# A change to a kernel

A Trainium2 kernel in Tile for eight cores. Each change is traced through the code before it is run; then its result is given, and at the end why.

## The inputs

From the reference program:

~~~python
D_MODEL = 1024
BATCH = 1
SEQ = 512
DEPTH = 1
RET_HEADS = 4
RET_DK = 256
RET_DV = 512
RET_QK = RET_HEADS * RET_DK
RET_V = RET_HEADS * RET_DV
RET_CHUNK = 128
ROPE_BASE = 10000.0
LRU_WIDTH = 1536
LRU_BLOCKS = 8
LRU_BLOCK = LRU_WIDTH // LRU_BLOCKS
CONV_WIDTH = 4
LRU_C = 8.0
N_GROUPS = 4
EXPERTS_PER_GROUP = 8
N_EXPERTS = N_GROUPS * EXPERTS_PER_GROUP
TOP_K = 2
D_EXPERT = 512
MOE_ROWS = 128
IN_WIDTHS = (RET_QK, RET_QK, RET_V, RET_V, LRU_WIDTH, LRU_WIDTH, 2 * D_MODEL)
LN_EPS = 1e-5
DEEPNORM_ALPHA = (2.0 * DEPTH) ** 0.25
DEEPNORM_BETA = (8.0 * DEPTH) ** -0.25
kernel_name = 'hybrid_retention_rglru_hmoe_deepnorm'
~~~

The reference program's inputs, by name, type and shape, before any split over the cores:

~~~text
x: bfloat16 [1, 512, 1024]
w_in: bfloat16 [1, 1024, 11264]
b_merge: bfloat16 [1, 2048]
conv_w: bfloat16 [1, 4, 1536]
conv_b: bfloat16 [1, 1536]
w_rg_r: bfloat16 [1, 8, 192, 192]
b_rg_r: bfloat16 [1, 1536]
w_rg_i: bfloat16 [1, 8, 192, 192]
b_rg_i: bfloat16 [1, 1536]
lru_lambda: bfloat16 [1, 1536]
w_ret_o: bfloat16 [1, 2048, 1024]
w_lru_o: bfloat16 [1, 1536, 1024]
w_out: bfloat16 [1, 1024, 1024]
ln1_g: bfloat16 [1, 1024]
ln1_b: bfloat16 [1, 1024]
w_group: bfloat16 [1, 1024, 4]
b_group: bfloat16 [1, 4]
w_exp_router: bfloat16 [1, 1024, 32]
b_exp_router: bfloat16 [1, 32]
w_e_gate: bfloat16 [1, 32, 1024, 512]
w_e_up: bfloat16 [1, 32, 1024, 512]
w_e_down: bfloat16 [1, 32, 512, 1024]
ln2_g: bfloat16 [1, 1024]
ln2_b: bfloat16 [1, 1024]
~~~

## The kernel

This version passes the check below. Parts that the changes do not touch are left out, as marked.

~~~python
import numpy as np
import ml_dtypes
import concourse.bass as bass
from concourse import mybir
from concourse.libnrt import CoreAddress, logical_to_physical_core_id
from concourse.replica_groups import get_dma_mask_from_physical
A = mybir.AluOpType
AF = mybir.ActivationFunctionType
F32 = mybir.dt.float32
BF = mybir.dt.bfloat16
U32 = mybir.dt.uint32
X = mybir.AxisListType.X
AX = ("core_a", "core_b", "hbm")
GROUPS = [list(range(8))]
ALPHA = 2.0 ** 0.25
EPS = 1e-5
CAP = 64
FIVE = [mybir.EngineType.PE, mybir.EngineType.Activation, mybir.EngineType.DVE, mybir.EngineType.Pool, mybir.EngineType.SP]
GELU = AF.Gelu_apprx_tanh
def input_shard_spec():
    return {
        "w_e_gate": (None, AX, None, None),
# ... lines 23 to 33 left out
    }
def _decay():
    half = 128
    inv = 10000.0 ** (-np.arange(half, dtype=np.float64) / half)
    n = np.arange(512, dtype=np.float64)
    ang = (np.arange(512, dtype=np.float32)[None, :] * inv.astype(np.float32)[:, None]).astype(np.float64)
    cos, sin = np.cos(ang), np.sin(ang)
    lg = [np.log1p(-(2.0 ** (-5.0 - h))) for h in range(4)]
    return n, cos, sin, lg
def _own_queries(b):
    t = np.arange(512)
    return t[(t // 8) % 2 == b]
def _q_tables():
    n, cos, sin, lg = _decay()
    out = np.zeros((8, 128, 2, 256))
    for c in range(8):
        up = np.exp(lg[c // 2] * n)[None, :]
        own = _own_queries(c % 2)
        out[c, :, 0], out[c, :, 1] = (cos * up)[:, own], (sin * up)[:, own]
    return out.astype(ml_dtypes.bfloat16)
def _k_tables():
    n, cos, sin, lg = _decay()
    out = np.zeros((4, 128, 2, 512))
    for h in range(4):
        dn = np.exp(-lg[h] * n)[None, :] / 16.0
        out[h, :, 0], out[h, :, 1] = cos * dn, sin * dn
    return out.astype(ml_dtypes.bfloat16)
def _mask_tables():
    m = np.arange(128)
    out = np.zeros((2, 128, 64))
    for b in range(2):
        out[b] = m[:, None] <= _own_queries(b)[:64][None, :]
    return out.astype(ml_dtypes.bfloat16)
def _consts_bf():
    p = np.arange(128)
    ident = np.eye(128)
# ... lines 70 to 80 left out
    return np.concatenate(parts, axis=1).astype(ml_dtypes.bfloat16)
def _consts_f32():
    p = np.arange(128)
    avg = (p[:, None] % 64 == p[None, :] % 64) * 0.5
# ... lines 85 to 94 left out
    return np.concatenate([np.eye(128), avg, avg4, res.reshape(128, 128), iota32, sgn], axis=1).astype(ml_dtypes.bfloat16)
def _consts_rows():
    p = np.arange(128)
    out = np.zeros((4, 256))
    for q in range(4):
        out[q, 0:128] = p // 32 == q
        out[q, 128:256] = p // 64 == q
    return out.astype(ml_dtypes.bfloat16)
def kernel(tc, ins, outs):
    nc = tc.nc
    pe, ve, ac, gp, sy = nc.tensor, nc.vector, nc.scalar, nc.gpsimd, nc.sync
    out = outs[0]
    qt_d = nc.inline_tensor(_q_tables(), name="q_tabs")
    kt_d = nc.inline_tensor(_k_tables(), name="k_tabs")
# ... lines 109 to 113 left out
    pid = sy.partition_id()
    head = pid // 2
    gpid = gp.partition_id()
    w_in = ins["w_in"][0].rearrange("(c p) n -> p c n", p=128)
    x_d = ins["x"][0]
    from contextlib import ExitStack
    with ExitStack() as st:
        cp = st.enter_context(tc.sbuf_pool(name="const", bufs=1))
        wp = st.enter_context(tc.sbuf_pool(name="wts", bufs=1))
        ps = st.enter_context(tc.psum_pool(name="ps", bufs=8))
        def bank(dt=F32, w=512, name="ps"):
            return ps.tile([128, w], dt, name=name, tag="ps")
        SD = mybir.DependencyInfo(mybir.DependencyClass.Sync, mybir.DependencyReason.DATA)
        ND = mybir.DependencyInfo(mybir.DependencyClass.NoSync, mybir.DependencyReason.DATA)
        def after(inst, ref):
            tc.add_manual_dep(inst.ins, ref.ins.name, SD)
        rows = cp.tile([10, 192], BF, name="rows")
        for i, nm in ((7, "lru_lambda"), (5, "b_rg_r"), (6, "b_rg_i")):
# ... lines 132 to 135 left out
        idt = cp.tile([128, 128], BF, name="idt")
        sy.dma_start(out=idt[:], in_=cb_d[:, 0:128])
        ident = idt[:]
        ap_ = st.enter_context(tc.sbuf_pool(name="act", bufs=1))
        xs = ap_.tile([128, 4, 1024], BF, name="xs", tag="T8a")
        for k in range(4):
            sy.dma_start(out=xs[:, k, :], in_=x_d[128 * k : 128 * k + 128, :])
        wl = wp.tile([128, 8, 512], BF, name="wl", tag="E5")
        sy.dma_start(out=wl[:, :, 0:256], in_=w_in[:, :, bass.ds(6144 + 192 * pid, 256)])
        sy.dma_start(out=wl[:, :, 256:512], in_=w_in[:, :, bass.ds(7680 + 192 * pid, 256)])
        wqk = wp.tile([128, 2, 8, 256], BF, name="wqk", tag="W0")
        wv = wp.tile([128, 8, 512], BF, name="wv", tag="W1")
        wg = wp.tile([128, 8, 512], BF, name="wg", tag="W2")
        wmt = wp.tile([128, 2, 8, 256], BF, name="wmt", tag="W3")
        wq, wk, wm = wqk[:, 0], wqk[:, 1], wmt[:, 0]
        tb = wmt[:, 1].rearrange("p a b -> p (a b)")
        kt = tb[:, 0:1024].rearrange("p (a n) -> p a n", a=2)
        qt = tb[:, 1024:1536].rearrange("p (a n) -> p a n", a=2)
        cmask = tb[:, 1536:1600]
        sy.dma_start(out=wm, in_=w_in[:, :, bass.ds(9216 + 256 * pid, 256)])
        sy.dma_start(out=wk, in_=w_in[:, :, bass.ds(1024 + 256 * head, 256)])
        wrg = wp.tile([128, 2, 192], BF, name="wrg")
        wrg1 = wp.tile([128, 2, 192], BF, name="wrg1")
        gp.memset(wrg1[64:128], 0.0)
        for a, nm in enumerate(("w_rg_r", "w_rg_i")):
            sy.dma_start(out=wrg[:, a, :], in_=ins[nm][0, 0, 0:128, :])
            sy.dma_start(out=wrg1[0:64, a, :], in_=ins[nm][0, 0, 128:192, :])
        sy.dma_start(out=kt, in_=kt_d[bass.ds(head, 1), :, :, :].rearrange("o p a n -> p (o a) n"))
        sy.dma_start(out=qt, in_=qt_d[bass.ds(pid, 1), :, :, :].rearrange("o p a n -> p (o a) n"))
        sy.dma_start(out=cmask, in_=mt_d[bass.ds(pid % 2, 1), :, :].rearrange("o p n -> p (o n)"))
        sy.dma_start(out=wq, in_=w_in[:, :, bass.ds(256 * head, 256)])
        sy.dma_start(out=wv[:], in_=w_in[:, :, bass.ds(2048 + 512 * head, 512)])
        sy.dma_start(out=wg[:], in_=w_in[:, :, bass.ds(4096 + 512 * head, 512)])
        wlo = wp.tile([128, 1024], BF, name="wlo")
        wlo1 = wp.tile([128, 1024], BF, name="wlo1")
        gp.memset(wlo1[64:128], 0.0)
        sy.dma_start(out=wlo[:], in_=ins["w_lru_o"][0, 0:128, :])
        sy.dma_start(out=wlo1[0:64], in_=ins["w_lru_o"][0, 128:192, :])
        cbt = cp.tile([128, 688], BF, name="cbt")
        sy.dma_start(out=cbt[:], in_=cb_d[:, 128:816])
# ... lines 176 to 182 left out
        wro = wp.tile([128, 4, 1024], BF, name="wro")
        sy.dma_start(out=wro[:], in_=ins["w_ret_o"][0].rearrange("(h t p) n -> h p t n", h=4, p=128)[bass.ds(head, 1)].rearrange("o p t n -> p (o t) n"))
        xo = cp.tile([128, 512], BF, name="xo")
# ... lines 186 to 189 left out
        wo_ = [wp.tile([128, 4, 1024], BF, name=f"wo{i}", tag=f"W{4 + i}") for i in range(2)]
        cf = cp.tile([128, 128 * 4 + 35], F32, name="cf")
        cfb = ap_.tile([128, 128 * 4 + 35], BF, name="cfb", tag="tg")
        sy.dma_start(out=cfb[:], in_=cf_d[:, :])
        gp.tensor_copy(out=cf[:], in_=cfb[:])
        gp.tensor_scalar(out=cf[:, 384:512], in0=cfb[:, 384:512], scalar1=ALPHA, scalar2=None, op0=A.mult)
        lnp = cp.tile([128, 2, 512], BF, name="lnp")
        lnq = cp.tile([128, 2, 256], BF, name="lnq")
# ... lines 198 to 205 left out
        wrt = cp.tile([128, 8, 36], BF, name="wrt")
        gp.dma_start(out=wrt[:, :, 0:4], in_=ins["w_group"][0].rearrange("(c p) n -> p c n", p=128))
        gp.dma_start(out=wrt[:, :, 4:36], in_=ins["w_exp_router"][0].rearrange("(c p) n -> p c n", p=128))
        rbias = cp.tile([64, 36], BF, name="rbias")
        gp.dma_start(out=rbias[:, 0:4], in_=ins["b_group"][0, :].partition_broadcast(64))
        gp.dma_start(out=rbias[:, 4:36], in_=ins["b_exp_router"][0, :].partition_broadcast(64))
        gbr = cp.tile([16, 128], BF, name="gbr")
        for a, nm in enumerate(("ln1_g", "ln1_b")):
            gp.dma_start(out=gbr[8 * a : 8 * a + 8, :], in_=ins[nm][0].rearrange("(c p) -> c p", p=128))
        eid = cp.tile([128, 4], F32, name="eid")
        sy.dma_start(out=eid[:], in_=ei_d[bass.ds(pid, 1), :, :].rearrange("o p e -> p (o e)"))
        wexp, wdma = {}, []
        srcs = {"g": "w_e_gate", "u": "w_e_up", "d": "w_e_down"}
        order = [("g", 0), ("u", 0), ("g", 1), ("u", 1), ("g", 2), ("u", 2), ("g", 3), ("u", 3), ("d", 0), ("d", 1), ("d", 2), ("d", 3)]
        def load_expert(i, ref=None, cs=slice(None)):
            nm, e = order[i]
            if (nm, e) not in wexp:
                wexp[nm, e] = wp.tile(
                    [128, 8, 512] if nm != "d" else [128, 4, 1024], BF, name=f"e{nm}{e}", tag=f"E{i}" if i < 6 else f"W{i - 6}"
                )
            w_ = wexp[nm, e]
            d_ = sy.dma_start(out=w_[:, cs, :], in_=ins[srcs[nm]][0, e].rearrange("(c p) n -> p c n", p=128)[:, cs, :])
            if len(wdma) >= 2:
                after(d_, wdma[-2])
            if ref is not None:
                after(d_, ref)
            wdma.append(d_)
        for i in range(3):
            load_expert(i)
        ioe = cp.tile([128, 64, 16], BF, name="ioe")
        gp.tensor_copy(out=ioe[:], in_=iota.unsqueeze(2).to_broadcast([128, 64, 16]))
        wz = cp.tile([128, 512], BF, name="wz")
        ve.memset(wz[:], 0.0)
        def warm(n, behind=None):
            p_ = bank()
            for i in range(n):
                m_ = pe.matmul(p_[:], lhsT=wz[:, 0:128], rhs=wz[:], start=True, stop=True)
                if behind is not None:
                    tc.add_manual_dep(m_.ins, behind.ins.name, ND)
            return m_
        wtab = cp.tile([128, 2], F32, name="wtab")
        ac.preload_act_table_set("natural_log_exp_and_others")
        warm(7)
        xT = ap_.tile([128, 8, 512], BF, name="xT", tag="T8b")
# ... lines 250 to 258 left out
        par = cp.tile([128, 2, 12], F32, name="par")
# ... lines 260 to 263 left out
        ve.tensor_copy(out=par[:, 0, 0:10], in_=pp0[:, 0:10])
        ve.tensor_copy(out=par[0:64, 1, 0:8], in_=pp0[0:64, 16:24])
        hb = cp.tile([128, 2, 5], F32, name="hb")
        ve.tensor_scalar(out=hb[:], in0=par[:, :, 5:10], scalar1=0.5, scalar2=None, op0=A.mult)
        lam = par[:, :, 7]
        spt = cp.tile([128, 2, 8], F32, name="spt")
        ab_, ee, w1p, lnw, wm1, rc, y0, cc = (spt[:, :, i] for i in range(8))
        ac.activation(out=ab_, in_=lam, func=AF.Abs)
        ac.activation(out=ee, in_=ab_, func=AF.Exp, scale=-1.0)
        ve.tensor_scalar(out=w1p, in0=ee, scalar1=1.0, scalar2=None, op0=A.add)
        ac.activation(out=lnw, in_=w1p, func=AF.Ln)
        ve.tensor_scalar(out=wm1, in0=w1p, scalar1=1.0, scalar2=1e-30, op0=A.subtract, op1=A.max)
        ve.reciprocal(out=rc, in_=wm1)
        ve.tensor_tensor(out=y0, in0=lnw, in1=ee, op=A.mult)
        ve.tensor_tensor(out=y0, in0=y0, in1=rc, op=A.mult)
        ve.tensor_scalar(out=wm1, in0=lam, scalar1=-1.0, scalar2=0.0, op0=A.mult, op1=A.max)
        ve.tensor_tensor(out=y0, in0=y0, in1=wm1, op=A.add)
        cpos = cp.tile([128, 2], F32, name="cpos")
        cneg = cp.tile([128, 2], F32, name="cneg")
        ve.tensor_scalar(out=cpos[:], in0=y0, scalar1=4.0, scalar2=None, op0=A.mult)
        ve.tensor_scalar(out=cneg[:], in0=y0, scalar1=-4.0, scalar2=None, op0=A.mult)
# ... lines 285 to 295 left out
        PT = (128, 64)
# ... lines 297 to 300 left out
        for t in range(2):
            P = PT[t]
            acc = ap_.tile([P, 512], F32, name=f"uc{t}")
# ... lines 304 to 309 left out
            b_ = ap_.tile([128, 512], BF, name=f"ucb{t}")
# ... lines 311 to 314 left out
        for t in range(2):
            if t == 0:
                gt = ap_.tile([128, 4, 512], F32, name="gt", tag="T8d")
            ac.activation(out=gt[0 : PT[t], t, :], in_=g_ps[t], func=GELU)
            gl.append(gt[0 : PT[t], t, :])
        xTq = ap_.tile([128, 8, 256], BF, name="xTq", tag="xTq")
# ... lines 321 to 325 left out
        gs = ap_.tile([128, 8, 2, 4, 16], BF, name="gs", tag="gs")
        for a in range(2):
# ... lines 328 to 335 left out
        gr = ap_.tile([128, 8, 128], BF, name="gr")
        with tc.collective(replica_groups=GROUPS, shared_outs=[gr[:]], sems=1) as cc_:
            (recv,) = cc_.sems
            inc = cc_.remote_dma_broadcast_einops(
                gr[:], gs[:].rearrange("p s a k j -> p s (a k j)"), remote_sem=recv, rearrange="R p S f -> S p R f"
            )
            cc_.wait_inc(recv, inc, acquire=[gr[:]])
        grv = gr[:].rearrange("p (w r) (a t) -> p w (r a) t", w=2, a=2)
        def rope(w_, rhs, N, tab, nm):
            raw = ap_.tile([128, 2, N], BF, name=f"{nm}raw", tag="rt" if nm == "k" else "qraw")
            p2 = [bank(), bank()] if N == 512 else [bank()] * 2
            for t in range(2):
                o_ = p2[t][:, 0:N] if N == 512 else p2[t][:, N * t : N * t + N]
                for c in range(8):
                    pe.matmul(o_, lhsT=w_[:, c, 128 * t : 128 * t + 128], rhs=rhs[:, c, :], start=c == 0, stop=c == 7)
                if N == 512:
                    ac.copy(out=raw[:, t, :], in_=o_)
            if N != 512:
                ac.copy(out=raw[:], in_=p2[0][:].rearrange("p (t n) -> p t n", t=2))
            rot = ap_.tile([128, 2, N], BF, name=f"{nm}rot")
            t1 = ap_.tile([128, 4, N], BF, name=f"{nm}tmp", tag="tmp")
            co, si = tab[:, 0:1, :].to_broadcast([128, 2, N]), tab[:, 1:2, :].to_broadcast([128, 2, N])
            ve.tensor_tensor(out=t1[:, 0:2, :], in0=raw[:], in1=co, op=A.mult)
            ve.tensor_tensor(out=t1[:, 2:4, :], in0=raw[:], in1=si, op=A.mult)
            ve.tensor_tensor(out=rot[:, 0, :], in0=t1[:, 0, :], in1=t1[:, 3, :], op=A.subtract)
            ve.tensor_tensor(out=rot[:, 1, :], in0=t1[:, 2, :], in1=t1[:, 1, :], op=A.add)
            return rot
        kr = rope(wk, xT, 512, kt, "k")
        tha = ap_.tile([128, 4, 512], F32, name="tha", tag="T8a")
        th = [[tha[0 : PT[t], 2 * t + a, :] for a in range(2)] for t in range(2)]
        for t in range(2):
            P = PT[t]
# ... lines 368 to 374 left out
        for t in range(2):
            P = PT[t]
            t_ = gt[0:P, 2 + t, :]
            ac.activation(out=t_, in_=th[t][0], func=AF.Tanh, scale=cpos[0:P, t : t + 1], bias=cpos[0:P, t : t + 1])
            tv.append(t_)
        for t in range(2):
            P = PT[t]
            a_ = ap_.tile([P, 512], F32, name=f"a{t}")
            ac.activation(out=a_[:], in_=th[t][0], func=AF.Exp, scale=cneg[0:P, t : t + 1], bias=cneg[0:P, t : t + 1])
            av.append(a_)
        for t in range(2):
            P = PT[t]
# ... lines 387 to 397 left out
            l_ = ap_.tile([128, 512], BF, name=f"lru{t}")
            if t == 1:
                gp.memset(l_[64:128], 0.0)
            ve.tensor_tensor(out=l_[0:P], in0=hs, in1=gl[t], op=A.mult)
            lru.append(l_)
        qr = rope(wq, xTq, 256, qt, "q")
        vs = ap_.tile([128, 4], F32, name="vs")
        vn = ap_.tile([128, 4], F32, name="vn")
        vc = ap_.tile([128, 4, 512], BF, name="vc")
        vr = ap_.tile([128, 4, 512], F32, name="vr", tag="T8c")
        for k in range(4):
            p_ = bank()
            for c in range(8):
                pe.matmul(p_[:], lhsT=xT[:, c, 128 * k : 128 * k + 128], rhs=wv[:, c, :], start=c == 0, stop=c == 7)
            ac.activation(out=vr[:, k, :], in_=p_[:], func=AF.Copy, accum_out=vs[:, k : k + 1])
            ve.tensor_scalar(out=vn[:, k : k + 1], in0=vs[:, k : k + 1], scalar1=1.0 / 512.0, scalar2=None, op0=A.mult)
            ve.tensor_scalar(out=vc[:, k, :], in0=vr[:, k, :], scalar1=vn[:, k : k + 1], scalar2=None, op0=A.subtract)
        sg = ap_.tile([128, 4, 256], BF, name="sg")
        tg = ap_.tile([128, 4, 256], BF, name="tg", tag="tg")
# ... lines 417 to 429 left out
        def to_owner(recv_t, send_t, pat, stream=None, **sizes):
            with tc.collective(replica_groups=GROUPS, shared_outs=[recv_t], sems=1, stream=stream) as cc_:
                (recv,) = cc_.sems
                inc = cc_.remote_dma_broadcast_einops(recv_t, send_t, remote_sem=recv, rearrange=pat, sizes=sizes or None)
                cc_.wait_inc(recv, inc, acquire=[recv_t])
        sT = ap_.tile([128, 4, 256], BF, name="sT")
        for m in range(4):
            p_ = bank()
            N = 256 - 64 * m
            for t in range(2):
                pe.matmul(p_[:, 0:N], lhsT=kr[:, t, 128 * m : 128 * m + 128], rhs=qr[:, t, 64 * m : 256], start=t == 0, stop=t == 1)
# ... lines 441 to 443 left out
        ls = ap_.tile([128, 4096], BF, name="ls", tag="T8d")
        lr = ap_.tile([128, 4096], BF, name="lr", tag="T8a")
        for k in range(4):
            for hh in range(2):
# ... lines 448 to 453 left out
                else:
                    ls_op = ve.tensor_copy(out=o_, in_=p_[:])
        load_expert(3, ls_op)
        to_owner(lr[:], ls[:], "R (S j) f -> S (R j) f")
        lnr = ap_.tile([4, 1792], BF, name="lnr", tag="tmp")
# ... lines 459 to 461 left out
        ac.dma_start(out=lrow, in_=rw_d[:, :])
        for a, nm in enumerate(("g", "b")):
# ... lines 464 to 467 left out
        gbt = cp.tile([128, 2, 8], F32, name="gbt")
        gbb = cp.tile([128, 16], BF, name="gbb")
        ve.tensor_copy(out=gbb[:], in_=gbp[:, 0:16])
        ve.tensor_copy(out=gbt[:], in_=gbp[:, 0:16].rearrange("p (a c) -> p a c", a=2))
        wrg2 = cp.tile([128, 1, 8, 36], F32, name="wrg2")
        for a in range(1):
            gp.tensor_tensor(out=wrg2[:, a], in0=wrt[:], in1=gbt[:, a, :].unsqueeze(2).to_broadcast([128, 8, 36]), op=A.mult)
        rt = ap_.tile([128, 4, 256], BF, name="rt", tag="rt")
        sq = ap_.tile([128, 4, 256], BF, name="sq", tag="tg")
# ... lines 477 to 492 left out
        rs = ap_.tile([128, 2], F32, name="rs")
        mh = cp.tile([128, 8], F32, name="mh")
        ve.memset(mh[:], -0.5)
        ve.memset(mh[:, 4:8], 2.718281828459045)
        ve.tensor_scalar(out=rs[:], in0=pq[:, 0:2], scalar1=4.0 / 512.0, scalar2=4.0 * EPS, op0=A.mult, op1=A.add)
        rstd = ap_.tile([128, 2], F32, name="rstd")
        gp.tensor_tensor(out=rstd[:], in0=rs[:], in1=mh[:, 0:2], op=A.pow)
        rsd = ap_.tile([128, 2048], BF, name="rsd", tag="T8c")
        rr = ap_.tile([128, 2048], BF, name="rr", tag="T8b")
        for i in range(2):
            for hh in range(2):
# ... lines 504 to 512 left out
                else:
                    rs_op = ve.tensor_scalar(out=o_, in0=p_[:], scalar1=rstd[:, i : i + 1], scalar2=None, op0=A.mult)
        for i in range(4, 6):
            load_expert(i, rs_op)
        load_expert(6, rs_op, slice(0, 5))
# ... lines 518 to 525 left out
        ncs = cp.tile([64, 36], F32, name="ncs")
        cst = cp.tile([64, 36], F32, name="cst")
        ncs_op = ve.tensor_scalar(out=ncs[:], in0=pcs[0:64, 0:36], scalar1=-1.0, scalar2=None, op0=A.mult)
        tc.add_manual_dep(ncs_op.ins, rs_op.ins.name, ND)
        ve.tensor_tensor(out=cst[:], in0=pcs[0:64, 36:72], in1=rbias[:], op=A.add)
# ... lines 531 to 534 left out
        p_ = bank()
        for a in range(2):
            pe.matmul(p_[:, 256 * a : 256 * a + 256], lhsT=lrow[0:4, 0:128], rhs=ln2r[:, a, :], start=True, stop=True)
        ac.copy(out=lnq[:], in_=p_[:].rearrange("p (a f) -> p a f", a=2))
# ... lines 539 to 546 left out
        m1 = ap_.tile([128, 8, 64], F32, name="m1", tag="a0")
# ... lines 548 to 551 left out
        mT = ap_.tile([128, 8, 64], BF, name="mT", tag="qraw")
        m2 = ap_.tile([128, 8, 64], F32, name="m2", tag="a1")
# ... lines 554 to 567 left out
        epsc = cp.tile([128, 9], F32, name="epsc")
        ve.memset(epsc[:], 0.0)
        ve.memset(epsc[:, 1:2], EPS)
        def stat_bank(ng, mat):
            w_ = 3 if ng == 2 else 9
            p_ = bank()
            pe.matmul(p_[:, 0:w_], lhsT=mat, rhs=epsc[:, 0:w_], start=True, stop=False)
            return p_
        def group_stats(zs, ng, p_, mat, nm, behind=()):
            w_ = 3 if ng == 2 else 9
            s6 = cp.tile([128, 6 * len(zs)], F32, name=f"s6{nm}")
            mv = cp.tile([128, 10], F32, name=f"mv{nm}")
            if ng == 4:
                ve.memset(mv[:, 5:6], 1.0)
            for i, z in enumerate(zs):
                b_ = ve.bn_stats(out=s6[:, 6 * i : 6 * i + 6], in_=z)
                for ref in behind:
                    tc.add_manual_dep(b_.ins, ref.ins.name, ND)
            ve.bn_aggr(out=mv[:, 0:2], in_=s6[:])
            q_ = cp.tile([128, 12], F32, name=f"q_{nm}")
# ... lines 588 to 604 left out
        xp = ap_.tile([128, 512], F32, name="xp", tag="uc1")
# ... lines 606 to 623 left out
        xpT = ap_.tile([128, 4, 128], F32, name="xpT", tag="a0")
        ac.copy(out=xpT[:], in_=pt[:].rearrange("p (c t) -> p c t", c=4))
# ... lines 626 to 631 left out
        x1 = ap_.tile([128, 512], F32, name="x1", tag="gs")
        ve.scalar_tensor_tensor(out=x1[:], in0=xp[:], scalar=mu, in1=lnp[:, 0, :], op0=A.subtract, op1=A.mult)
        x1h = ap_.tile([128, 512], BF, name="x1h", tag="ucb1")
# ... lines 635 to 637 left out
        xall = ap_.tile([128, 2, 8, 256], BF, name="xall", tag="T8c")
        with tc.collective(replica_groups=GROUPS, shared_outs=[xall[:, 0]], sems=1, stream="x0") as cc_:
# ... lines 640 to 642 left out
            )
            cc_.wait_inc(recv, inc, acquire=[xall[:, 0]])
        rb = ap_.tile([64, 36], F32, name="rb")
        rb_op = ve.scalar_tensor_tensor(out=rb[:], in0=ncs[:], scalar=mu[0:64, :], in1=pl[0:64, 0:36], op0=A.mult, op1=A.add)
        tc.add_manual_dep(rb_op.ins, xh_op.ins.name, ND)
        def x1b(a, behind):
            fs = slice(256 + 128 * a, 384 + 128 * a)
            i_ = ve.scalar_tensor_tensor(out=x1h[:, fs], in0=x1[:, fs], scalar=rsd1, in1=lnp[:, 1, fs], op0=A.mult, op1=A.add)
            tc.add_manual_dep(i_.ins, behind.ins.name, ND)
            return i_
        xa_op = x1b(0, rb_op)
        lg = ap_.tile([64, 4 + 36], F32, name="lg")
        gp.memset(lg[:, 0:4], -3e38)
        lg2_op = ve.scalar_tensor_tensor(out=lg[:, 4:40], in0=rb[:], scalar=rsd1[0:64, :], in1=cst[:], op0=A.mult, op1=A.add)
        tc.add_manual_dep(lg2_op.ins, xa_op.ins.name, ND)
        g8 = ap_.tile([64, 8], F32, name="g8")
        gi = ap_.tile([64, 8], U32, name="gi")
        g8_op = ve.max(out=g8[:], in_=lg[:, 0:8])
        xb_op = x1b(1, g8_op)
        gex = ap_.tile([64, 4], F32, name="gex")
        gd = ap_.tile([64, 4], F32, name="gd")
        gd_op = ve.tensor_scalar(out=gd[:], in0=lg[:, 4:8], scalar1=g8[:, 0:1], scalar2=None, op0=A.subtract)
        tc.add_manual_dep(gd_op.ins, xb_op.ins.name, ND)
        gex_op = gp.tensor_tensor(out=gex[:], in0=mh[0:64, 4:8], in1=gd[:], op=A.pow)
        ve.max_index(out=gi[:], in_max=g8[:], in_values=lg[:, 0:8])
        sm = ap_.tile([64, 16], F32, name="sm")
        pen = ap_.tile([64, 4], F32, name="pen")
        ve.tensor_tensor(out=pen[:], in0=iota32[0:64, 4:8], in1=gi[:, 0:1].to_broadcast([64, 4]), op=A.not_equal)
        em = ap_.tile([64, 32], F32, name="em")
# ... lines 672 to 675 left out
        e8 = ap_.tile([64, 8], F32, name="e8")
        ei = ap_.tile([64, 8], U32, name="ei")
        ve.max(out=e8[:], in_=em[:])
        sd_op = ve.tensor_tensor(out=sm[:, 6:7], in0=e8[:, 0:1], in1=e8[:, 1:2], op=A.subtract)
        ei_op = ve.max_index(out=ei[:], in_max=e8[:], in_values=em[:])
        tc.add_manual_dep(ei_op.ins, sd_op.ins.name, ND)
        def to_all(recv_t, send_t, pat, stream, **sizes):
            with tc.collective(replica_groups=GROUPS, shared_outs=[recv_t], sems=1, stream=stream) as cc_:
                (recv,) = cc_.sems
                inc = cc_.remote_dma_broadcast_einops(recv_t, send_t, remote_sem=recv, repeat=pat, sizes=sizes)
                cc_.wait_inc(recv, inc, acquire=[recv_t])
        to_all(xall[:, 1], x1h[:, 256:512], "R (q j) f -> S (R j) q f", "x1", j=16)
        ti = ap_.tile([64, 4], F32, name="ti")
        ix = ap_.tile([128, 4, 4], F32, name="ix")
        ti_op = ve.tensor_copy(out=ti[:, 0:2], in_=ei[:, 0:2])
        red_op = ve.tensor_reduce(out=sm[:, 2:3], in_=gex[:], op=A.add, axis=X)
        tc.add_manual_dep(red_op.ins, sd_op.ins.name, ND)
        tc.add_manual_dep(ti_op.ins, red_op.ins.name, ND)
        ac.activation(out=ti[:, 3:4], in_=sm[:, 6:7], func=AF.Tanh, scale=0.5)
        tw_op = ve.reciprocal(out=ti[:, 2:3], in_=sm[:, 2:3])
        to_all(ix[:], ti[:], "R (k j) i -> S (R j) k i", "b", j=16)
        mk = ap_.tile([128, 16], BF, name="mk")
        mt = ap_.tile([128, 8, 4], BF, name="mt")
        ixv = ix[:, :, 0:2].unsqueeze(3).to_broadcast([128, 4, 2, 4])
        ve.tensor_tensor(out=mt[:].rearrange("p (k i) e -> p k i e", i=2), in0=ixv, in1=eid[:].unsqueeze(1).unsqueeze(1).to_broadcast([128, 4, 2, 4]), op=A.is_equal)
# ... lines 701 to 710 left out
        off = ap_.tile([128, 16], F32, name="off")
        ve.tensor_scalar(out=off[:], in0=mk[:], scalar1=-4096.0, scalar2=4096.0, op0=A.mult, op1=A.add)
        pos = ap_.tile([128, 16], BF, name="pos")
        ve.tensor_tensor(out=pos[:], in0=off[:], in1=pc[:, 0:16], op=A.add)
        sel = ap_.tile([128, 64, 16], BF, name="sel", tag="qrot")
# ... lines 716 to 718 left out
        posf = cp.tile([128, 4, 4], F32, name="posf")
        pf_op = ve.tensor_tensor(out=posf[:].rearrange("p k e -> p (k e)"), in0=off[:], in1=pc[:, 0:16], op=A.add)
        tc.add_manual_dep(pf_op.ins, sel_op.ins.name, ND)
# ... lines 722 to 724 left out
        cnt = cp.tile([128, 9], F32, name="cnt")
        cnu = cp.tile([128, 1], U32, name="cnu")
        ve.tensor_reduce(out=cnt[:, 0:1], in_=pn[:, 0:4], op=A.max, axis=X)
        ve.tensor_scalar(out=cnt[:, 1:8], in0=iota32[:, 1:8], scalar1=float(CAP), scalar2=cnt[:, 0:1], op0=A.mult, op1=A.is_lt)
        ve.tensor_reduce(out=cnt[:, 8:9], in_=cnt[:, 1:8], op=A.add, axis=X)
        ve.tensor_copy(out=cnu[:], in_=cnt[:, 8:9])
        wm_ = ap_.tile([128, 8, 4], BF, name="wm_")
        wts = ap_.tile([128, 4, 2], F32, name="wts")
        ve.tensor_scalar(out=wts[:, :, 0], in0=ix[:, :, 3], scalar1=0.5, scalar2=0.5, op0=A.mult, op1=A.add)
        ve.tensor_scalar(out=wts[:, :, 1], in0=ix[:, :, 3], scalar1=-0.5, scalar2=0.5, op0=A.mult, op1=A.add)
        ve.tensor_tensor(out=wts[:], in0=wts[:], in1=ix[:, :, 2:3].to_broadcast([128, 4, 2]), op=A.mult)
        web = ap_.tile([128, 16], BF, name="web")
# ... lines 737 to 741 left out
        ve.tensor_tensor(out=web[:].rearrange("p (k e) -> p k e", k=4), in0=wmv[:, 0], in1=wmv[:, 1], op=A.add)
        selw = ap_.tile([128, 16, 64], BF, name="selw", tag="krot")
        ve.tensor_tensor(out=selw[:].rearrange("p a s -> p s a"), in0=sel[:], in1=web[:].unsqueeze(1).to_broadcast([128, 64, 16]), op=A.mult)
        load_expert(6, tw_op, slice(5, 8))
        for i in range(7, 12):
            load_expert(i, tw_op)
        xr_op = gp.tensor_tensor(out=x1[:], in0=x1[:], in1=rsd1.to_broadcast([128, 512]), op=A.mult)
        tc.add_manual_dep(xr_op.ins, sel_op.ins.name, SD)
        gp.tensor_tensor(out=x1[:], in0=x1[:], in1=lnp[:, 1, :], op=A.add)
        xg = ap_.tile([128, 8, 256], BF, name="xg", tag="tmp")
# ... lines 752 to 766 left out
        selT = ap_.tile([128, 2, 512], BF, name="selT", tag="sT")
        p_ = bank(BF, 1024)
# ... lines 769 to 772 left out
        ac.copy(out=selT[:], in_=p_[:].rearrange("p (a n) -> p a n", a=2))
        more = nc.values_load(cnu[0:1, 0:1], engines=FIVE, min_val=0, max_val=512 // CAP - 1)
        yb = ap_.tile([128, 2, 1024], BF, name="yb", tag="vc")
        hT = []
        for e in range(4):
# ... lines 778 to 786 left out
            sl = ap_.tile([128, 256], F32, name="sl", bufs=2)
            ac.activation(out=sl[:], in_=pgu[:, 0:256], func=AF.Silu)
            h_ = ap_.tile([128, 256], BF, name="hT", bufs=4)
            ve.tensor_tensor(out=h_[:], in0=sl[:], in1=pgu[:, 256:512], op=A.mult)
            hT.append(h_)
        def down(pr):
            for hh in range(2):
                py = bank()
                for f in range(4):
                    for b in range(2):
                        pe.matmul(
                            py[64 * b : 64 * b + 64, :], lhsT=hT[2 * pr + b][:, 64 * f : 64 * f + 64],
                            rhs=wexp["d", 2 * pr + b][:, f, 512 * hh : 512 * hh + 512], start=f == 0, stop=f == 3,
                        )
                ac.copy(out=yb[:, pr, 512 * hh : 512 * hh + 512], in_=py[:])
        yrs, yss, pcbs = [], [], []
        last = []
        def combine(u, pr, banks, hh):
            for i in (hh, hh + 2):
                k = 2 * u + i // 2
                m_ = pe.matmul(
                    banks[i][:], lhsT=selT[:, pr, 128 * k : 128 * k + 128], rhs=yb[:, pr, 512 * hh : 512 * hh + 512],
                    start=pr == 0, stop=pr == 1,
                )
                if last:
                    tc.add_manual_dep(m_.ins, last[-1].ins.name, ND)
                last.append(m_)
        def take_out(u, hh):
            for i in (hh, hh + 2):
                o_ = yss[u][:, 512 * i : 512 * i + 512]
                if u == 0 and (i == 2 or i == 1):
                    ve.tensor_copy(out=o_, in_=pcbs[u][i][:])
                else:
                    ac.copy(out=o_, in_=pcbs[u][i][:])
        for u in range(2):
            yss.append(ap_.tile([128, 2048], BF, name=f"ys{u}", tag=("T8a", "T8d")[u]))
            yrs.append(ap_.tile([128, 2048], BF, name=f"yr{u}", tag=("yr1", "xTq")[u]))
        down(0)
        pcbs.append([bank() for _ in range(4)])
        for hh in range(2):
# ... lines 827 to 831 left out
        for hh in range(2):
# ... lines 833 to 840 left out
        with tc.If(more > 0):
            with tc.For_i(0, more):
                ve.tensor_scalar(out=posf[:], in0=posf[:], scalar1=float(CAP), scalar2=None, op0=A.subtract)
                with tc.For_i(0, 4) as e_:
# ... lines 845 to 847 left out
                    pos_e = ap_.tile([128, 4], BF, name="pos_e")
                    web_e = ap_.tile([128, 4], F32, name="web_e")
# ... lines 850 to 872 left out
                    h_ = ap_.tile([128, 4, 64], BF, name="h_e", tag="hT", bufs=4)
                    with tc.For_i(0, 4) as f_:
# ... lines 875 to 881 left out
                        sl = ap_.tile([128, 64], F32, name="sl_e", tag="sl", bufs=2)
# ... lines 883 to 904 left out
        for u in range(2):
            rv, sd = [t_[u][:].rearrange("p (k h f) -> p h k f", k=2, h=2) for t_ in (yrs, yss)]
            with tc.collective(replica_groups=GROUPS, shared_outs=[yrs[u][:]], sems=1, stream=f"y{u}") as cc_:
# ... lines 908 to 913 left out
                )
                cc_.wait_inc(recv, inc, acquire=[yrs[u][:]])
        oall = ap_.tile([128, 4, 1024], BF, name="oall", tag="T8b")
        gp.memset(oall[:], 0.0)
# ... lines 918 to 929 left out
        for u in range(2):
            pz = pzs[u]
            for k in range(2):
                for q in range(4):
# ... lines 934 to 937 left out
                    if u == 1:
                        tc.add_manual_dep(fd_.ins, mm_op.ins.name, ND)
            mu2, rsd2, (v_op, mm_op) = group_stats([pz[:, 0:256]], 4, sb[u], avg4, f"b{u}", prev)
            o1 = ap_.tile([128, 256], F32, name=f"o1{u}", tag=f"uc{u}")
            ob = ap_.tile([128, 256], BF, name=f"ob{u}", tag=f"ucb{u}")
            o1_op = ve.scalar_tensor_tensor(out=o1[:], in0=pz[:, 0:256], scalar=mu2, in1=lnq[:, 0, :], op0=A.subtract, op1=A.mult)
            tc.add_manual_dep(o1_op.ins, v_op.ins.name, ND)
# ... lines 945 to 947 left out
            with tc.collective(replica_groups=GROUPS, shared_outs=[mine], sems=2, stream=f"o{u}") as cc_:
                for arm in tc.SwitchCoreId([mybir.EngineType.Pool], n=128):
# ... lines 950 to 966 left out
                    if me == 0:
# ... lines 968 to 971 left out
                        for k in range(2):
                            cc_.wait_inc(cc_.sems[k], total, acquire=[oall[:, 2 * u + k]])
            for k in range(2):
                (sy if k == 0 else ac).dma_start(out=ov[2 * u + k], in_=oall[:, 2 * u + k, :])
~~~

## The check

Each version is built for the chip and then run in the instruction-level simulator with its race detector on. The run must end, and the outputs must be finite and agree with the reference within bounds. A version can fail by a data race, a semaphore race, a deadlock, NaN or inf, wrong values, a read of memory that it has not written, or a refusal by the build. The simulator fills memory that was never written with NaN and refuses most reads of bytes that still belong to an earlier tile. Tile gives a tile its slot at its first write; tiles of one tag take their slots in the order in which the code first writes them, while other ready work may be reordered; a deadlock over slots is found when the kernel is built. The race detector takes semaphore waits and drains, with what follows from them, as order. Queue order serves between TensorE's matmuls and transposes, except in the row-tile case below; on another engine it does not order a compute instruction's write after an earlier compute instruction's read, whatever the distance. It also counts as data races, when nothing orders them, two engines on one PSUM bank and 32-partition quadrant, reads included; two matmuls from different row tiles of one tiling mode into one bank and quadrant; and two Pool instructions in which different Q7 cores both read or both write the same 16 partitions, the cores being counted from each operand's start partition. A wait on an engine's compute instruction covers its earlier compute instructions. Most reads of SBUF or PSUM bytes last written under another tensor's name are refused, padding included.

## Change 1, to the kernel above

~~~diff
--- before.py
+++ after.py
@@ -53,10 +53,11 @@
     return out.astype(ml_dtypes.bfloat16)
 def _k_tables():
     n, cos, sin, lg = _decay()
-    out = np.zeros((4, 128, 2, 512))
-    for h in range(4):
-        dn = np.exp(-lg[h] * n)[None, :] / 16.0
-        out[h, :, 0], out[h, :, 1] = cos * dn, sin * dn
+    out = np.zeros((8, 128, 2, 256))
+    for c in range(8):
+        half = slice(256 * (c % 2), 256 * (c % 2) + 256)
+        dn = np.exp(-lg[c // 2] * n)[None, :] / 16.0
+        out[c, :, 0], out[c, :, 1] = (cos * dn)[:, half], (sin * dn)[:, half]
     return out.astype(ml_dtypes.bfloat16)
 def _mask_tables():
     m = np.arange(128)
@@ -114,6 +115,8 @@
     pid = sy.partition_id()
     head = pid // 2
     gpid = gp.partition_id()
+    ppid = pe.partition_id()
+    other = 2 * head + (pid + 1) % 2
     w_in = ins["w_in"][0].rearrange("(c p) n -> p c n", p=128)
     x_d = ins["x"][0]
     from contextlib import ExitStack
@@ -144,12 +147,12 @@
         sy.dma_start(out=wl[:, :, 0:256], in_=w_in[:, :, bass.ds(6144 + 192 * pid, 256)])
         sy.dma_start(out=wl[:, :, 256:512], in_=w_in[:, :, bass.ds(7680 + 192 * pid, 256)])
         wqk = wp.tile([128, 2, 8, 256], BF, name="wqk", tag="W0")
-        wv = wp.tile([128, 8, 512], BF, name="wv", tag="W1")
+        wv = wp.tile([128, 8, 256], BF, name="wv", tag="W1")
         wg = wp.tile([128, 8, 512], BF, name="wg", tag="W2")
         wmt = wp.tile([128, 2, 8, 256], BF, name="wmt", tag="W3")
         wq, wk, wm = wqk[:, 0], wqk[:, 1], wmt[:, 0]
         tb = wmt[:, 1].rearrange("p a b -> p (a b)")
-        kt = tb[:, 0:1024].rearrange("p (a n) -> p a n", a=2)
+        kt = tb[:, 0:512].rearrange("p (a n) -> p a n", a=2)
         qt = tb[:, 1024:1536].rearrange("p (a n) -> p a n", a=2)
         cmask = tb[:, 1536:1600]
         sy.dma_start(out=wm, in_=w_in[:, :, bass.ds(9216 + 256 * pid, 256)])
@@ -160,12 +163,13 @@
         for a, nm in enumerate(("w_rg_r", "w_rg_i")):
             sy.dma_start(out=wrg[:, a, :], in_=ins[nm][0, 0, 0:128, :])
             sy.dma_start(out=wrg1[0:64, a, :], in_=ins[nm][0, 0, 128:192, :])
-        sy.dma_start(out=kt, in_=kt_d[bass.ds(head, 1), :, :, :].rearrange("o p a n -> p (o a) n"))
+        sy.dma_start(out=kt, in_=kt_d[bass.ds(pid, 1), :, :, :].rearrange("o p a n -> p (o a) n"))
         sy.dma_start(out=qt, in_=qt_d[bass.ds(pid, 1), :, :, :].rearrange("o p a n -> p (o a) n"))
         sy.dma_start(out=cmask, in_=mt_d[bass.ds(pid % 2, 1), :, :].rearrange("o p n -> p (o n)"))
         sy.dma_start(out=wq, in_=w_in[:, :, bass.ds(256 * head, 256)])
-        sy.dma_start(out=wv[:], in_=w_in[:, :, bass.ds(2048 + 512 * head, 512)])
-        sy.dma_start(out=wg[:], in_=w_in[:, :, bass.ds(4096 + 512 * head, 512)])
+        sy.dma_start(out=wv[:], in_=w_in[:, :, bass.ds(2048 + 256 * pid, 256)])
+        for a, w_ in enumerate((pid, other)):
+            sy.dma_start(out=wg[:, :, 256 * a : 256 * a + 256], in_=w_in[:, :, bass.ds(4096 + 256 * w_, 256)])
         wlo = wp.tile([128, 1024], BF, name="wlo")
         wlo1 = wp.tile([128, 1024], BF, name="wlo1")
         gp.memset(wlo1[64:128], 0.0)
@@ -181,7 +185,11 @@
         e32 = cbt[:, 400:432]
         aI = [cbt[:, 432:560], cbt[:, 560:688]]
         wro = wp.tile([128, 4, 1024], BF, name="wro")
-        sy.dma_start(out=wro[:], in_=ins["w_ret_o"][0].rearrange("(h t p) n -> h p t n", h=4, p=128)[bass.ds(head, 1)].rearrange("o p t n -> p (o t) n"))
+        for a, w_ in enumerate((pid, other)):
+            sy.dma_start(
+                out=wro[:, 2 * a : 2 * a + 2, :],
+                in_=ins["w_ret_o"][0].rearrange("(h t p) n -> h p t n", h=8, p=128)[bass.ds(w_, 1)].rearrange("o p t n -> p (o t) n"),
+            )
         xo = cp.tile([128, 512], BF, name="xo")
         xv = x_d.rearrange("(k t) (h f) -> h k t f", k=4, h=2)
         for h in range(2):
@@ -217,21 +225,21 @@
         wexp, wdma = {}, []
         srcs = {"g": "w_e_gate", "u": "w_e_up", "d": "w_e_down"}
         order = [("g", 0), ("u", 0), ("g", 1), ("u", 1), ("g", 2), ("u", 2), ("g", 3), ("u", 3), ("d", 0), ("d", 1), ("d", 2), ("d", 3)]
-        def load_expert(i, ref=None, cs=slice(None)):
+        def load_expert(i, ref=None, cs=slice(None), ns=slice(None)):
             nm, e = order[i]
             if (nm, e) not in wexp:
                 wexp[nm, e] = wp.tile(
                     [128, 8, 512] if nm != "d" else [128, 4, 1024], BF, name=f"e{nm}{e}", tag=f"E{i}" if i < 6 else f"W{i - 6}"
                 )
             w_ = wexp[nm, e]
-            d_ = sy.dma_start(out=w_[:, cs, :], in_=ins[srcs[nm]][0, e].rearrange("(c p) n -> p c n", p=128)[:, cs, :])
+            d_ = sy.dma_start(out=w_[:, cs, ns], in_=ins[srcs[nm]][0, e].rearrange("(c p) n -> p c n", p=128)[:, cs, ns])
             if len(wdma) >= 2:
                 after(d_, wdma[-2])
             if ref is not None:
                 after(d_, ref)
             wdma.append(d_)
-        for i in range(3):
-            load_expert(i)
+        load_expert(0)
+        load_expert(1, None, slice(0, 4))
         ioe = cp.tile([128, 64, 16], BF, name="ioe")
         gp.tensor_copy(out=ioe[:], in_=iota.unsqueeze(2).to_broadcast([128, 64, 16]))
         wz = cp.tile([128, 512], BF, name="wz")
@@ -324,7 +332,7 @@
                 in_=xT[:, c, :].rearrange("p (a b j) -> p a b j", b=2, j=8)[:, :, bass.ds(gpid % 2, 1), :].rearrange("p a o j -> p a (o j)"),
             )
         gs = ap_.tile([128, 8, 2, 4, 16], BF, name="gs", tag="gs")
-        for a in range(2):
+        def merge(a):
             p_ = bank()
             for c in range(8):
                 pe.matmul(p_[:], lhsT=wm[:, c, 128 * a : 128 * a + 128], rhs=xT[:, c, :], start=c == 0, stop=c == 7)
@@ -333,34 +341,7 @@
                 in_=p_[:].rearrange("p (k s j) -> p k s j", k=4, s=8),
                 func=AF.Tanh, scale=0.5, bias=hb[:, 0, 3 + a : 4 + a],
             )
-        gr = ap_.tile([128, 8, 128], BF, name="gr")
-        with tc.collective(replica_groups=GROUPS, shared_outs=[gr[:]], sems=1) as cc_:
-            (recv,) = cc_.sems
-            inc = cc_.remote_dma_broadcast_einops(
-                gr[:], gs[:].rearrange("p s a k j -> p s (a k j)"), remote_sem=recv, rearrange="R p S f -> S p R f"
-            )
-            cc_.wait_inc(recv, inc, acquire=[gr[:]])
-        grv = gr[:].rearrange("p (w r) (a t) -> p w (r a) t", w=2, a=2)
-        def rope(w_, rhs, N, tab, nm):
-            raw = ap_.tile([128, 2, N], BF, name=f"{nm}raw", tag="rt" if nm == "k" else "qraw")
-            p2 = [bank(), bank()] if N == 512 else [bank()] * 2
-            for t in range(2):
-                o_ = p2[t][:, 0:N] if N == 512 else p2[t][:, N * t : N * t + N]
-                for c in range(8):
-                    pe.matmul(o_, lhsT=w_[:, c, 128 * t : 128 * t + 128], rhs=rhs[:, c, :], start=c == 0, stop=c == 7)
-                if N == 512:
-                    ac.copy(out=raw[:, t, :], in_=o_)
-            if N != 512:
-                ac.copy(out=raw[:], in_=p2[0][:].rearrange("p (t n) -> p t n", t=2))
-            rot = ap_.tile([128, 2, N], BF, name=f"{nm}rot")
-            t1 = ap_.tile([128, 4, N], BF, name=f"{nm}tmp", tag="tmp")
-            co, si = tab[:, 0:1, :].to_broadcast([128, 2, N]), tab[:, 1:2, :].to_broadcast([128, 2, N])
-            ve.tensor_tensor(out=t1[:, 0:2, :], in0=raw[:], in1=co, op=A.mult)
-            ve.tensor_tensor(out=t1[:, 2:4, :], in0=raw[:], in1=si, op=A.mult)
-            ve.tensor_tensor(out=rot[:, 0, :], in0=t1[:, 0, :], in1=t1[:, 3, :], op=A.subtract)
-            ve.tensor_tensor(out=rot[:, 1, :], in0=t1[:, 2, :], in1=t1[:, 1, :], op=A.add)
-            return rot
-        kr = rope(wk, xT, 512, kt, "k")
+        merge(0)
         tha = ap_.tile([128, 4, 512], F32, name="tha", tag="T8a")
         th = [[tha[0 : PT[t], 2 * t + a, :] for a in range(2)] for t in range(2)]
         for t in range(2):
@@ -377,6 +358,15 @@
             t_ = gt[0:P, 2 + t, :]
             ac.activation(out=t_, in_=th[t][0], func=AF.Tanh, scale=cpos[0:P, t : t + 1], bias=cpos[0:P, t : t + 1])
             tv.append(t_)
+        merge(1)
+        gr = ap_.tile([128, 8, 128], BF, name="gr")
+        with tc.collective(replica_groups=GROUPS, shared_outs=[gr[:]], sems=1) as cc_:
+            (recv,) = cc_.sems
+            inc = cc_.remote_dma_broadcast_einops(
+                gr[:], gs[:].rearrange("p s a k j -> p s (a k j)"), remote_sem=recv, rearrange="R p S f -> S p R f"
+            )
+            cc_.wait_inc(recv, inc, acquire=[gr[:]])
+        grv = gr[:].rearrange("p (w r) (a t) -> p w (r a) t", w=2, a=2)
         for t in range(2):
             P = PT[t]
             a_ = ap_.tile([P, 512], F32, name=f"a{t}")
@@ -400,18 +390,59 @@
                 gp.memset(l_[64:128], 0.0)
             ve.tensor_tensor(out=l_[0:P], in0=hs, in1=gl[t], op=A.mult)
             lru.append(l_)
-        qr = rope(wq, xTq, 256, qt, "q")
-        vs = ap_.tile([128, 4], F32, name="vs")
-        vn = ap_.tile([128, 4], F32, name="vn")
-        vc = ap_.tile([128, 4, 512], BF, name="vc")
-        vr = ap_.tile([128, 4, 512], F32, name="vr", tag="T8c")
-        for k in range(4):
+        def rope(w_, rhs, N, tab, nm, rot=None):
+            raw = ap_.tile([128, 2, N], BF, name=f"{nm}raw", tag="rt" if nm == "k" else "qraw")
+            p2 = [bank(), bank()] if N == 512 else [bank()] * 2
+            for t in range(2):
+                o_ = p2[t][:, 0:N] if N == 512 else p2[t][:, N * t : N * t + N]
+                for c in range(8):
+                    pe.matmul(o_, lhsT=w_[:, c, 128 * t : 128 * t + 128], rhs=rhs(c), start=c == 0, stop=c == 7)
+                if N == 512:
+                    ac.copy(out=raw[:, t, :], in_=o_)
+            if N != 512:
+                ac.copy(out=raw[:], in_=p2[0][:].rearrange("p (t n) -> p t n", t=2))
+            if rot is None:
+                rot = ap_.tile([128, 2, N], BF, name=f"{nm}rot")
+            t1 = ap_.tile([128, 4, N], BF, name=f"{nm}tmp", tag="tmp")
+            co, si = tab[:, 0:1, :].to_broadcast([128, 2, N]), tab[:, 1:2, :].to_broadcast([128, 2, N])
+            ve.tensor_tensor(out=t1[:, 0:2, :], in0=raw[:], in1=co, op=A.mult)
+            ve.tensor_tensor(out=t1[:, 2:4, :], in0=raw[:], in1=si, op=A.mult)
+            ve.tensor_tensor(out=rot[:, 0, :], in0=t1[:, 0, :], in1=t1[:, 3, :], op=A.subtract)
+            ve.tensor_tensor(out=rot[:, 1, :], in0=t1[:, 2, :], in1=t1[:, 1, :], op=A.add)
+            return rot
+        vv = ap_.tile([128, 4096], BF, name="vv", tag="T8c")
+        v_own, v_oth = vv[:, 0:1032], vv[:, 1032:2064]
+        k_own = vv[:, 2064:2576]
+        kf = ap_.tile([128, 2, 2, 256], BF, name="kf", tag="krot")
+        def to_pair(stream, whole, send, dst, own):
+            with tc.collective(replica_groups=GROUPS, shared_outs=[whole], sems=1, stream=stream) as cc_:
+                for arm in tc.SwitchCoreId([mybir.EngineType.Pool], n=128):
+                    me = arm.logical % 8
+                    ph = [logical_to_physical_core_id(arm.logical - me + c, arm.node_id_4) for c in (me, me ^ 1)]
+                    masks = [get_dma_mask_from_physical(ph[a], ph[1 - a]) for a in range(2)]
+                    if own:
+                        masks = [m_ & get_dma_mask_from_physical(p_, p_) for m_, p_ in zip(masks, ph)]
+                    dsts = []
+                    for p_ in ph if own else ph[1:]:
+                        to = CoreAddress.from_physical(p_)
+                        dsts.append(bass.Dst(dst(me % 2), rid=to.rid, pnc=to.pnc, write_sem=cc_.sems[0].sem))
+                    cc_.remote_dma_fused([bass.RemoteDMATransfer(dma_engine_mask=masks[0], srcs=[send], dsts=dsts)])
+                    n_ = [bin(m_).count("1") for m_ in masks]
+                    cc_.wait_inc(cc_.sems[0], n_[1] + (n_[0] if own else 0), acquire=[whole])
+        rope(wk, lambda c: xT[:, c, bass.ds(256 * (ppid % 2), 256)], 256, kt, "k", k_own.rearrange("p (t n) -> p t n", t=2))
+        to_pair("kx", kf[:], k_own, lambda b: kf[:, b].rearrange("p t n -> p (t n)"), True)
+        vs, vs_oth = v_own[:, 1024:1032].bitcast(F32), v_oth[:, 1024:1032].bitcast(F32)
+        for a in range(2):
             p_ = bank()
-            for c in range(8):
-                pe.matmul(p_[:], lhsT=xT[:, c, 128 * k : 128 * k + 128], rhs=wv[:, c, :], start=c == 0, stop=c == 7)
-            ac.activation(out=vr[:, k, :], in_=p_[:], func=AF.Copy, accum_out=vs[:, k : k + 1])
-            ve.tensor_scalar(out=vn[:, k : k + 1], in0=vs[:, k : k + 1], scalar1=1.0 / 512.0, scalar2=None, op0=A.mult)
-            ve.tensor_scalar(out=vc[:, k, :], in0=vr[:, k, :], scalar1=vn[:, k : k + 1], scalar2=None, op0=A.subtract)
+            for b in range(2):
+                k = 2 * a + b
+                for c in range(8):
+                    pe.matmul(p_[:, 256 * b : 256 * b + 256], lhsT=xT[:, c, 128 * k : 128 * k + 128], rhs=wv[:, c, :], start=c == 0, stop=c == 7)
+            for b in range(2):
+                k = 2 * a + b
+                ac.activation(out=v_own[:, 256 * k : 256 * k + 256], in_=p_[:, 256 * b : 256 * b + 256], func=AF.Copy, accum_out=vs[:, k : k + 1])
+        to_pair("vx", v_oth, v_own, lambda b: v_oth, False)
+        qr = rope(wq, lambda c: xTq[:, c, :], 256, qt, "q")
         sg = ap_.tile([128, 4, 256], BF, name="sg")
         tg = ap_.tile([128, 4, 256], BF, name="tg", tag="tg")
         for u in range(2):
@@ -427,6 +458,16 @@
             ve.scalar_tensor_tensor(
                 out=sg[:, 2 * u : 2 * u + 2, :], in0=tg[:, 2 * u : 2 * u + 2, :], scalar=1.0, in1=pv, op0=A.add, op1=A.mult
             )
+        vn = ap_.tile([128, 4], F32, name="vn")
+        vc = ap_.tile([128, 4, 512], BF, name="vc")
+        ve.tensor_tensor(out=vn[:], in0=vs, in1=vs_oth, op=A.add)
+        ve.tensor_scalar(out=vn[:], in0=vn[:], scalar1=1.0 / 512.0, scalar2=None, op0=A.mult)
+        for k in range(4):
+            for a, v_ in enumerate((v_own, v_oth)):
+                ve.tensor_scalar(
+                    out=vc[:, k, 256 * a : 256 * a + 256], in0=v_[:, 256 * k : 256 * k + 256], scalar1=vn[:, k : k + 1], scalar2=None,
+                    op0=A.subtract,
+                )
         def to_owner(recv_t, send_t, pat, stream=None, **sizes):
             with tc.collective(replica_groups=GROUPS, shared_outs=[recv_t], sems=1, stream=stream) as cc_:
                 (recv,) = cc_.sems
@@ -437,7 +478,7 @@
             p_ = bank()
             N = 256 - 64 * m
             for t in range(2):
-                pe.matmul(p_[:, 0:N], lhsT=kr[:, t, 128 * m : 128 * m + 128], rhs=qr[:, t, 64 * m : 256], start=t == 0, stop=t == 1)
+                pe.matmul(p_[:, 0:N], lhsT=kf[:, m // 2, t, 128 * (m % 2) : 128 * (m % 2) + 128], rhs=qr[:, t, 64 * m : 256], start=t == 0, stop=t == 1)
             ve.tensor_tensor(out=sT[:, m, 64 * m : 64 * m + 64], in0=p_[:, 0:64], in1=cmask, op=A.mult)
             if N > 64:
                 ac.copy(out=sT[:, m, 64 * m + 64 : 256], in_=p_[:, 64:N])
@@ -453,7 +494,8 @@
                     ac.copy(out=o_, in_=p_[:])
                 else:
                     ls_op = ve.tensor_copy(out=o_, in_=p_[:])
-        load_expert(3, ls_op)
+        load_expert(1, ls_op, slice(4, 8))
+        load_expert(2, ls_op, slice(0, 2))
         to_owner(lr[:], ls[:], "R (S j) f -> S (R j) f")
         lnr = ap_.tile([4, 1792], BF, name="lnr", tag="tmp")
         lrow = lnr[:, 0:256]
@@ -512,9 +554,9 @@
                     ac.activation(out=o_, in_=p_[:], func=AF.Copy, scale=rstd[:, i : i + 1])
                 else:
                     rs_op = ve.tensor_scalar(out=o_, in0=p_[:], scalar1=rstd[:, i : i + 1], scalar2=None, op0=A.mult)
-        for i in range(4, 6):
-            load_expert(i, rs_op)
-        load_expert(6, rs_op, slice(0, 5))
+        load_expert(2, rs_op, slice(2, 8))
+        load_expert(3, rs_op)
+        load_expert(4, rs_op, slice(0, 7))
         rr_op = to_owner(rr[:], rsd[:], "R (k S j) f -> S (R k j) f", k=2, j=8)
         pcs = bank()
         for a in range(2):
@@ -742,9 +784,13 @@
         ve.tensor_tensor(out=web[:].rearrange("p (k e) -> p k e", k=4), in0=wmv[:, 0], in1=wmv[:, 1], op=A.add)
         selw = ap_.tile([128, 16, 64], BF, name="selw", tag="krot")
         ve.tensor_tensor(out=selw[:].rearrange("p a s -> p s a"), in0=sel[:], in1=web[:].unsqueeze(1).to_broadcast([128, 64, 16]), op=A.mult)
-        load_expert(6, tw_op, slice(5, 8))
-        for i in range(7, 12):
+        load_expert(4, tw_op, slice(7, 8))
+        for i in range(5, 8):
             load_expert(i, tw_op)
+        for i in (8, 10):
+            for hh in range(2):
+                for b in range(2):
+                    load_expert(i + b, tw_op, slice(None), slice(512 * hh, 512 * hh + 512))
         xr_op = gp.tensor_tensor(out=x1[:], in0=x1[:], in1=rsd1.to_broadcast([128, 512]), op=A.mult)
         tc.add_manual_dep(xr_op.ins, sel_op.ins.name, SD)
         gp.tensor_tensor(out=x1[:], in0=x1[:], in1=lnp[:, 1, :], op=A.add)
~~~

### Trace

1. Hunks in order:
   - `_k_tables` becomes 8 tables of [128, 2, 256].
   - `ppid` and `other` are new scalars.
   - `wv` halves (tag W1), and `kt` becomes 512 columns of `wmt`.
   - `kt`, `wv`, `wg` and `wro` load by `pid` and `other`.
   - `load_expert` gains `ns`, and the early loads shrink to entry 0 and half of entry 1 of `order`.
   - The merge loop becomes `merge(a)`, called twice. The `gr` collective moves later.
   - `rope` moves after the LRU part. `vv` (tag T8c), `kf` (tag krot) and `to_pair` are new, with streams "kx" and "vx". The v matmuls share two banks, and `vs` is a bitcast inside `vv`.
   - `vn` and `vc` are computed after `sg`. The scores read `kf`.
   - Expert loads are split in four places.

2. K table and K halves. Core c holds positions 256·(c%2) to +255 for head c//2. The rhs is `xT[:, c, bass.ds(256 * (ppid % 2), 256)]`, so core 0 reads columns 0–255, and core 7 reads 256–511. The table load `kt_d[bass.ds(pid, 1), ...]` rearranges to [128, 2, 256], which is the shape of `kt`. The moving operand has N=256, within 512, and its register offset is in the free dimension. The parity bounds the slice at 512. Columns 512–1023 of `tb` stay unwritten; are they read? Only `kt`, `qt` (1024–1535) and `cmask` (1536–1599) view `tb`, so they are not.

3. `rope` for K with N=256. `[bank()] * 2` gives one bank. Group t=0 writes columns 0–255 with start at c=0 and stop at c=7, then t=1 writes 256–511. Does the second start destroy the first result? By the Trainium skill's PSUM page, the first-matmul flag clears written-bits over the bank but not the data, and the t=0 group is already complete. One `ac.copy` then reads all 512 columns, each written. The four vector ops write `k_own`, 512 bf16 elements of `vv`, viewed as [128, 2, 256].

4. "kx" exchange. The sender's destination is `kf[:, b]` with b = me%2, flattened to 512 elements, the same count as `k_own`. For me=0: ph = (core 0, core 1); dsts are itself and core 1, both at `kf[:, 0]`. For me=1 both destinations are at `kf[:, 1]`. So each core's `kf` gets index 0 from the even core and index 1 from the odd one, with no overlap. The score reads m=0, 1, 2, 3 as `kf[:, m // 2, t, 128 * (m % 2) ...]`: m=3 gives half 1, columns 128–255, positions 384–511. That is the original position order.

5. Does the semaphore count match? The mask used by a sender is mask(own→peer) & mask(own→own). `masks[1]` is mask(peer→me) & mask(peer→peer), exactly the peer's `masks[0]`. The receiver waits n_[1] + n_[0], one part from the peer and one from itself. Both must arrive in full, so no other mix of increments reaches the total. `acquire=[whole]` covers all of `kf`. Which engines the helper returns is not printed, and the Trainium skill does not say; no failure can be taken from that.

6. "vx" exchange. `v_own` is 0–1031, `v_oth` 1032–2063 and `k_own` 2064–2575, all within 4096 and disjoint. The send has 1032 elements and the destination 1032. One destination exists, and the wait is n_[1] with unfiltered masks, again the peer's own mask. The peer writes only `v_oth`; local writes go to the other two views, so remote data cannot land on a local write within this tile. `v_oth` is in `shared_outs`, as `xall[:, 0]` is in the x0 exchange.

7. The bitcast sums. `vs` starts at byte 2048 of the tile and `vs_oth` at (1032+1024)·2 = 4112, both multiples of 4; eight bf16 make four fp32. Accumulator k writes `vs[:, k : k + 1]` for k=0..3, so all 16 bytes are written before the send. Is the DMA of these fp32 bits as bf16 harmful, since some low halves look like NaN? The copy has bf16 on both sides and moves bytes. Arithmetic reads them only through the fp32 view, and the 1024 value columns are read separately. Whether a simulator test looks at values in such a copy is not shown.

8. V matmul banks. For a=0 the bank receives k=0 in columns 0–255 and k=1 in 256–511, each of 8 matmuls. Would ScalarE read the bank while TensorE fills its other half? The ScalarE instructions are in a second `for b` loop after both groups, and Tile serialises same-bank pairs of engines. a=1 gives k=2, 3 in a new bank.

9. Mean and order of V columns. `vn` = (own + other)/512, over 256+256 columns. `vc[:, k, 0:256]` is the own half and 256–511 the other. `wg` loads columns 256·pid and then 256·other; `wro` loads row blocks pid and other, with h=8, t=2, p=128 making 2048 rows. Core 3: head 1, other = 2 + 0 = 2; core 2: other = 3. Value, gate and output weights therefore share the permutation, and the sum over 512 and the square sum are symmetric. Parts of the normalisation are unprinted. Storing v in bf16 before subtraction costs one rounding of the value.

10. Merge. `merge(0)` and `merge(1)` write the two `a` slices of `gs`, and the collective with `gs` comes after both. `gr` is used only later. The moved block's names (`wm`, `hb`, `xT`) are written earlier. `xT` (T8b) is last read by v in the printed code, before `rr` takes that tag.

11. Tags. T8c: `vv` 8192 B against `vr` 8192 B. krot: `kf` 2048 B, then `selw` 2048 B. `ktmp` shrinks and tag `tmp` remains 4096 B through `xg`. `kraw` shrinks under `rt`. W1 keeps 8192 B through entry 7 of `order`. In code order `vv` precedes `rsd` and `xall`, and its readers (sends, the `vn` add, the `vc` ops) precede `rsd`'s first write. `vc` precedes `yb`. No tag has a tenant that waits for a later one.

12. Expert loads. Pieces: 0; 1 [0:4] and [4:8]; 2 [0:2] and [2:8]; 3; 4 [0:7] and [7:8]; 5, 6, 7 whole; 8 to 11 in two column halves each. All chunks are covered once. Tag order: W0, W1, W2 (8), W3 (9), then W4 (10), W5 (11); the former tenants are read in earlier phases. The refs `ls_op`, `rs_op` and `tw_op` are all traced before use, and `wdma[-2]` only points back. Can the SP queue lock? Each wait is on an earlier load (`wdma[-2]`) or on compute that precedes it and needs no later load.

13. Pool order. "gr", "kx" and "vx" are traced in the same order on every core, and within each arm the send precedes the wait. A pair therefore cannot wait on each other's unsent transfer.

14. Weighing: no printed line leads to a failure. The riskiest new access is the vector read of `vs_oth` and `v_oth` after the peer's write, closed by `cc_.wait_inc(cc_.sems[0], n_[1] + (n_[0] if own else 0), acquire=[whole])`. Remaining risk lies in the engine masks and the fp32 bits carried as bf16. The expectation is that the version passes.

Verdict before the run: it passes the check (chance of passing: 74 in 100).

### Result

The version produced NaN or inf.

~~~text
concourse.bass_interp.WorkerFailure: Worker process crashed during simulation: 4 (exit code 1), 6 (exit code 1)
Worker 4 raised bass_rust.NonfiniteError: vv_403 has 1 nan elements, 0.0007570251937984497%
(The other workers' errors are in this exception's `raised`, and on stderr.)
~~~

## Trying a fix

Step 7 asked about the fp32 sums carried as bf16 and left it open whether the simulator tests such values; the run answers it. Worker 4 reports 1 NaN element in `vv_403`. One in 0.000757% is 132096 elements, that is 128 partitions of 1032 columns, the size of `v_own` and of `v_oth`. The change's line `to_pair("vx", v_oth, v_own, lambda b: v_oth, False)` moves four fp32 sums as eight bf16 elements. A sum's low 16 bits are mantissa bits, which may form a bf16 NaN while the sum is finite. A type true to the sums on both sides of the transfer would avoid this. An fp32 view supplies it: each sum is one element, and a pair of finite bf16 values cannot form an fp32 NaN or inf, since the upper value gives the exponent. Rounding the sums to bf16 would cost precision. `kf` and `k_own` hold only bf16, and `ti` is sent as fp32.

~~~diff
--- before.py
+++ after.py
@@ -442,5 +442,5 @@
                 k = 2 * a + b
                 ac.activation(out=v_own[:, 256 * k : 256 * k + 256], in_=p_[:, 256 * b : 256 * b + 256], func=AF.Copy, accum_out=vs[:, k : k + 1])
-        to_pair("vx", v_oth, v_own, lambda b: v_oth, False)
+        to_pair("vx", v_oth.bitcast(F32), v_own.bitcast(F32), lambda b: v_oth.bitcast(F32), False)
         qr = rope(wq, lambda c: xTq[:, c, :], 256, qt, "q")
         sg = ap_.tile([128, 4, 256], BF, name="sg")
~~~

Both views become 516 fp32 elements per partition, the same 2064 bytes, starting at bytes 0 and 2064, both multiples of 4. The nonfinite test stays active on the real sums, and later bf16 reads still test every value. Engine masks and counts are unchanged. The new risk is that the collective treats a bitcast view differently when ordering the bf16 readers; a fault behind the first, in the exchange or the later expert loads, may also show. A pass is likely. Chance of passing: 77 in 100.

The patched version passed the check.

The message gives the NaN element in `vv_403` for worker 4 only; worker 6 is shown as crashed, and its own message is not printed. The pass confirms that the transfer's element type decided the result. It does not show which of the three bitcasts was needed, and the patched version was not run on a chip. The patch only quiets the check: the same 2064 bytes per partition move as before. It gives up no overlap and no part of the change. Another place would be an fp32 tile for the sums, exchanged apart, as `ti` is.

## Why change 1 failed

The deciding rule is that this simulator judges finiteness by the dtype of the access, so a finite fp32 value can fail in a copy typed bf16. It comes from the message and from the run that passed. Before the change `vs` was an F32 tile of its own, read as F32 and never sent.

On a chip only the checker objects: both sides of the copy are bf16, so by the Trainium skill's DMA page nothing is cast, and the sums would arrive as the same bytes (not run).

The trace in hindsight. Step 7 reached the place and let it go. It asked whether "some low halves look like NaN" and answered "The copy has bf16 on both sides and moves bytes", which is true of the chip, then left the simulator's test as "not shown". The stated check lists NaN or inf as a failure without limiting it to the outputs. The printed shapes gave the odds: four fp32 sums on 128 partitions are 512 low halves per core, each NaN for 254 of 65536 patterns, about once in 258 if uniform. Across eight cores a hit was nearly certain once the transfer's values were tested. Step 14 carried it only as a remaining risk, at 74.

Step 13's ground is also false. "The send precedes the wait" treats `cc_.wait_inc` as a wait executed in the arm. By default it executes nothing; this core's later accesses to `whole` wait for the count. Its conclusion stands, and the wait named in step 14 holds in that sense. Step 3 also miscounts: of its four vector ops the first two write the temporary `t1`, and only the last two write `k_own`; nothing turns on it.

To carry over. When fp32 data is packed by bitcast into a bf16 tile that a transfer reads as bf16, count how many low halves can be NaN or inf patterns. This simulator tests finiteness in the dtype of the access, here the bf16 of the transfer, even where the chip would only copy bytes.
